# A change to a kernel

A Trainium2 kernel in raw Bass. Each change is traced through the code before it is run; then its result is given, and at the end why.

## The inputs

From the reference program:

~~~python
D_MODEL = 1024
BATCH = 1
SEQ = 512
DEPTH = 2
LRU_WIDTH = D_MODEL
LRU_BLOCKS = 8
LRU_BLOCK_W = LRU_WIDTH // LRU_BLOCKS
CONV_W = 4
LRU_C = 8.0
MLA_HEADS = 8
QK_NOPE = 128
QK_ROPE = 64
QK_HEAD = QK_NOPE + QK_ROPE
V_HEAD = D_MODEL // MLA_HEADS
Q_RANK = 256
KV_RANK = 128
ROPE_THETA = 10000.0
Q_BLOCK = 128
D_FF = -(-8 * D_MODEL // (3 * 256)) * 256
EPS = 1e-6
D_IN = LRU_WIDTH + Q_RANK + KV_RANK + QK_ROPE + 2 * D_MODEL
IN_SPLIT_POINTS = (LRU_WIDTH,
                   LRU_WIDTH + Q_RANK,
                   LRU_WIDTH + Q_RANK + KV_RANK,
                   LRU_WIDTH + Q_RANK + KV_RANK + QK_ROPE,
                   LRU_WIDTH + Q_RANK + KV_RANK + QK_ROPE + D_MODEL)
DEPTH_2 = 1
D_MIX = D_MODEL
MLSTM_WIDTH = D_MIX // 2
MLSTM_HEADS = 4
MLSTM_HEAD_DIM = MLSTM_WIDTH // MLSTM_HEADS
MLSTM_CHUNK = 64
CONV_WIDTH = 4
POOL_WIDTH = D_MIX - MLSTM_WIDTH
POOL_WINDOWS = (2, 4, 8, 16)
POOL_GROUPS = len(POOL_WINDOWS)
N_EXPERTS = 32
TOP_K = 4
def setup_inputs(seed=0):
    out = dict(first_inputs(seed))
    for name, value in second_inputs(seed + 1).items():
        if name != "x":
            out[name + "_2"] = value
    return out
def setup_inputs(seed=0):
    import zlib
    import numpy as np
    out = dict(_drawn_inputs(seed))
    spreads = {}
    factors = {'lru_ba': 8.0,
     'lru_bx': 4.388,
     'q_norm_g': 8.0,
     'kv_norm_g': 5.631,
     'ig_b_2': 64.0,
     'b_gate_2': 8.0,
     'b_up_2': 24.771,
     'b_down_2': 8.0,
     'head_norm_g_2': 2.855}
    for name, (base, spread) in spreads.items():
        noise = np.random.default_rng([zlib.crc32(name.encode()), seed]).standard_normal(out[name].shape)
        drawn = base * np.exp(spread * noise) if base else spread * noise
        out[name] = __import__('jax').numpy.asarray(drawn.astype(out[name].dtype))
    for name, factor in factors.items():
        out[name] = (out[name] * factor).astype(out[name].dtype)
    return out
~~~

## The kernel

This version passes the check below. Parts that the changes do not touch are left out, as marked.

~~~python
from contextlib import ExitStack
import numpy as np
import concourse.bass as bass
from concourse import mybir
F32 = mybir.dt.float32
F32R = mybir.dt.float32r
BF16 = mybir.dt.bfloat16
I32 = mybir.dt.int32
U32 = mybir.dt.uint32
ACT = mybir.ActivationFunctionType
ALU = mybir.AluOpType
AX = mybir.AxisListType
P = 128
D = 1024
S = 512
KD = D // P
NT = S // P
DEPTH = 2
HEADS = 8
NOPE, ROPE = 128, 64
QR, KVR = 256, 128
DFF = 2816
NF = DFF // P // 2
C_Q = D
C_KV = D + QR
C_KR = C_KV + KVR
C_GA = C_KR + ROPE
C_GB = C_GA + D
KB = 1024
LRU_C = 8.0
V_BADA, V_CW, V_CB, V_BA, V_BX, V_AP, V_QG, V_KVG = 0, 48, 80, 88, 96, 104, 112, 114
V_FIN, NVEC = 115, 123
K_ID, K_J2, K_ONE = 0, 128, 256
K_INVF, K_SG, K_PH, K_E6, K_E5, K_MOD = 384, 385, 386, 387, 388, 389
K_KEPT = 390
K_MASK, K_TRI, K_LT = 390, 518, 646
K_INV, K_I32, K_I48 = 774, 790, 822
K_I64 = 892
NK = 1020
RAW_SLOTS, W_SLOTS = 4, 3
ADA_CHUNKS = 6 * D // 256
SLOT = 2048
class Signals:
    def __init__(self, nc, ctx, names, at, tag=""):
        self.sem = {n: ctx.enter_context(nc.semaphore(n + tag)) for n in names.split()}
        self.count = {n: 0 for n in self.sem}
        self.at, self.known = at, dict(at)
    def inc(self, name, number=None, also=(), n=1):
        self.count[name] += n
        for key in [(name, number), *also]:
            self.at[key] = (name, self.count[name])
        return self.sem[name], n
    def event(self, name, number=None):
        sem, value = self.known[name, number] if self.known else (next(iter(self.sem)), 1)
        return self.sem[sem], value
    def last(self, name):
        return self.sem[name], self.count[name]
FIRST_ADA = 8
OWN_AFTER = [("kv", 0)] + [("ga", i) for i in range(4)] + [("gb", i) for i in range(4)] + [("out", i) for i in range(3)] + [("fi", j) for j in range(1, 5)]
NEXT_AFTER = [("fi", j) for j in range(5, NF)] + [("fo", j) for j in range(KD)] + [("fi", NF + j) for j in range(1, NF)]
# ... lines 61 to 76 left out
W_CHUNKS = [c for c in layer_chunks(1) if c[2]]
W_INDEX = {(k, i): n for n, (k, i, _) in enumerate(W_CHUNKS)}
class Part:
    def __init__(self, sg, l, chunks, prev, used, hi):
        self.sg, self.l, self.chunks, self.prev, self.used, self.hi = sg, l, chunks, prev, used, hi
        self.pieces = [c for c in chunks if c[2]]
        self.position = {c[:2]: n for n, c in enumerate(chunks)}
        self.ada = [c[:2] for c in chunks if not c[2]]
        self.ada_after = {chunks[n - 1][:2]: self.ada.index(c[:2]) for n, c in enumerate(chunks) if not c[2]}
        self.raw_from = prev.raw_from + len(prev.chunks) if prev else 0
        self.w_from = prev.w_from + len(prev.pieces) if prev else 0
    def raw(self, n):
        return (n + self.raw_from) % RAW_SLOTS
    def w(self, n):
        return (n + self.w_from) % W_SLOTS
    def raw_free(self, n):
        if n >= RAW_SLOTS:
            return [self.sg.event(self.used, n - RAW_SLOTS)]
        return [self.prev.sg.event(self.prev.used, len(self.prev.chunks) + n - RAW_SLOTS)] if self.prev else []
    def w_free(self, n):
        if n >= W_SLOTS:
            return [self.sg.event("w_used", n - W_SLOTS)]
        return [self.prev.sg.event("w_used", len(self.prev.pieces) + n - W_SLOTS)] if self.prev else []
def high(act, m, L, n):
    kind, i, _ = L.pieces[n]
    c, size = L.position[kind, i], FLOATS.get(kind, SLOT)
    act.wait_ge(*L.sg.event("raw", c))
    for e in L.w_free(n):
        act.wait_ge(*e)
    act.activation(m["WHI"][:, L.w(n), 0:size], m["RAW"][:, L.raw(c), 0:size], ACT.Copy).then_inc(*L.sg.inc(L.hi, n))
def low(v, m, L, n):
    kind, i, _ = L.pieces[n]
    c, size = L.position[kind, i], FLOATS.get(kind, SLOT)
    v.wait_ge(*L.sg.event(L.hi, n))
    v.tensor_tensor(m["WLO"][:, L.w(n), 0:size], m["RAW"][:, L.raw(c), 0:size],
                    m["WHI"].bitcast(F32)[:, L.w(n), 0:size], ALU.subtract).then_inc(*L.sg.inc(L.used, c, also=[("w", n)]))
AHEAD = 2
GROUPS_OF = {"lru": 2, "q": 2, "kv": 2, "ga": 2, "gb": 2, "uq": 0, "ukv": 8, "out": 2, "fi": 2, "fo": 1}
def first_groups():
    first, g = {}, 0
    for kind, i, _ in W_CHUNKS:
        first[kind, i] = g
        g += GROUPS_OF[kind]
    return first
FIRST_GROUP = first_groups()
GROUPS = sum(GROUPS_OF[kind] for kind, _, _ in W_CHUNKS)
assert GROUPS % 4 == 0
P_AT = [0, 128, 384, 768]
T_AT = [0, 512, 896, 1152]
def split3(pe, out, lhi, llo, rhi, rlo, start, stop):
    pe.matmul(out, lhi, rhi, start=start, stop=False)
    pe.matmul(out, lhi, rlo, start=False, stop=False)
    return pe.matmul(out, llo, rhi, start=False, stop=stop)
def column_sums(pe, out, sq, one, first, last):
    for t in range(NT):
        ins = pe.matmul(out[:, t:t + 1], sq[:, t * P:(t + 1) * P], one[:, 0:1], start=first and t == 0, stop=last, skip_group_check=True)
    return ins
def spread(pe, out, cols, ident):
    for t in range(NT):
        ins = pe.matmul(out[:, t * P:(t + 1) * P], cols[:, t:t + 1].broadcast_to([P, P]), ident, start=True, stop=True)
    return ins
# ... lines 138 to 155 left out
LAYER_SIGNALS = """step_act step_dve raw_in0 raw_in1 raw_in2 raw_in3 vec_in lruw_in raw_used w_hi pe_step
# ... lines 157 to 159 left out
    sg, l = L.sg, L.l
# ... lines 161 to 215 left out
def score_bank(b, q):
    w = (q + 1) * P
    return {3: b[0][:, 0:w], 2: b[1][:, 0:w], 0: b[1][:, 384:512], 1: b[2][:, 0:w]}[q]
Q_ORDER = (1, 0, 2, 3)
FLOATS = {"fo": NF * P}
SCALE = (NOPE + ROPE) ** -0.5
def layer_act(act, L, after, start, m, b):
    K, X, HH, sg = m["K"], m["X"], m["HH"], L.sg
    fed = [AHEAD if L.prev else 0]
    def feed(upto):
        while fed[0] <= min(upto, len(W_CHUNKS) - 1):
            high(act, m, L, fed[0])
            fed[0] += 1
    def square(t, k):
        if (t, k) >= (1, 2):
            act.wait_ge(*sg.event("sq_used", (t, k - 2) if k >= 2 else (t - 1, KD - 2 + k)))
        act.activation(m["sq"][:, k % 2, :], X[:, k, :], ACT.Square).then_inc(*sg.inc("act_sq", (t, k)))
        if t == 2 and L.l == DEPTH - 1:
            if k >= 2:
                act.wait_ge(*sg.event("sqg_used", k - 2))
            act.activation(m["sqg"][:, k % 2, :], X[:, k, :], ACT.Square, scale=m["vec"][:, V_FIN + k:V_FIN + k + 1]).then_inc(*sg.inc("act_sq", ("g", k)))
# ... lines 237 to 334 left out
    def rounded(h):
        act.wait_ge(*sg.event("y", h))
        act.activation(m["yh"][:, h, :], m["ya"][:, h, :], ACT.Copy).then_inc(*sg.inc("act_hi", ("y", h)))
# ... lines 338 to 398 left out
    K, X, HH, HL, vec, mod, sg = m["K"], m["X"], m["HH"], m["HL"], m["vec"], m["mod"], L.sg
# ... lines 400 to 416 left out
    def feed(upto):
        while nw[0] <= min(upto, len(W_CHUNKS) - 1):
            if not L.chunks[fed[0]][2]:
                ada()
                continue
            low(v, m, L, nw[0])
            nw[0] += 1
            fed[0] += 1
    def modulate(bank, lo, hi, *also):
        v.tensor_tensor(mod[:, lo:hi], bank[:, lo:hi], vec[:, V_BADA + lo:V_BADA + hi], ALU.add).then_inc(*sg.inc("step_dve"))
        v.wait_ge(*sg.last("step_dve"))
        for a, e, x, op in ((8, 16, 1.0, ALU.add), (16, 24, 0.5, ALU.mult), (32, 40, 1.0, ALU.add)):
            a, e = max(a, lo), min(e, hi)
            if a < e:
                v.tensor_scalar(mod[:, a:e], mod[:, a:e], x, None, op).then_inc(*sg.inc("step_dve"))
                v.wait_ge(*sg.last("step_dve"))
        v.nop().then_inc(*sg.inc("ada_out", lo, also=also))
# ... lines 434 to 554 left out
    def low_y(h):
        v.wait_ge(*sg.event("act_hi", ("y", h)))
        v.tensor_tensor(m["yl"][:, h, :], m["ya"][:, h, :], f(m["yh"])[:, h, :], ALU.subtract).then_inc(*sg.inc("dve_lo", ("y", h), also=[("yl", h)]))
# ... lines 558 to 605 left out
        for src, dst, key, used, number, squared in sets:
# ... lines 607 to 614 left out
    def residual(kind, i, count, gain, also=()):
        g = FIRST_GROUP[kind, i]
        for j in range(count):
            k = (i * count + j) % KD
            v.wait_ge(*sg.event("acc", g + j))
            v.scalar_tensor_tensor(X[:, k, :], b[(g + j) % 4][:], mod[:, gain + k:gain + k + 1], X[:, k, :],
                                           ALU.mult, ALU.add).then_inc(*sg.inc("dve_free", g + j, also=[("free", g + j), *also]))
# ... lines 622 to 660 left out
def layer_pe(pe, L, m, b):
    K, HH, HL, sg = m["K"], m["HH"], m["HL"], L.sg
    one = K[:, K_ONE:K_ONE + P]
    def bank(g):
        if g >= 4:
            pe.wait_ge(*sg.event("free", g - 4))
        elif L.prev:
            pe.wait_ge(*L.prev.sg.event("free", GROUPS + g - 4))
        return b[g % 4]
    def weights(n):
        pe.wait_ge(*sg.event("w", n))
        return m["WHI"][:, L.w(n), :], m["WLO"][:, L.w(n), :]
    def stat(t):
        k = KD - 1
        both = t == 2 and L.l == DEPTH - 1
        pe.wait_ge(*sg.event("summed", (t, k - 1)))
        column_sums(pe, b[4][:, 0:NT], m["sums"], one, True, False)
        if both:
            pe.wait_ge(*sg.event("summed", ("g", k - 1)))
            column_sums(pe, b[5][:, 0:NT], m["sumg"], one, True, False)
        pe.wait_ge(*sg.event("act_sq", (t, k)))
        ins = column_sums(pe, b[4][:, 0:NT], m["sq"][:, k % 2, :], one, False, True)
        if both:
            ins.then_inc(*sg.inc("pe_step", also=[("sums", t)]))
            pe.wait_ge(*sg.event("act_sq", ("g", k)))
            ins = column_sums(pe, b[5][:, 0:NT], m["sqg"][:, k % 2, :], one, False, True)
        ins.then_inc(*sg.inc("pe_step", also=[("sq_used", (t, k)), ("stat", t)]))
    def root(t):
        pe.wait_ge(*sg.event("rc", t))
        spread(pe, b[4], m["rc"], K[:, K_ID:K_ID + P]).then_inc(*sg.inc("pe_step", also=[("spread", t)]))
    def ada_columns(kind, i):
        r = L.ada_after.get((kind, i))
        if r is None:
            return
        which, chunk = L.ada[r]
        if which == "own" and r == 0:
            pe.wait_ge(*sg.event("act_out", ("lru_tanh", 3)))
        pe.wait_ge(*sg.event("ada_acc", r))
        for j in range(2):
            c = 2 * chunk + j
            ins = pe.matmul(b[7 if which == "own" else 6][:, c:c + 1], m["acc"][:, r % 2, j * P:(j + 1) * P], one[:, 0:1], start=True, stop=True)
        ins.then_inc(*sg.inc("pe_step", also=[("ada_col", r)]))
    def dense(kind, i, xh=HH, xl=HL, norm=None):
        n, g = W_INDEX[kind, i], FIRST_GROUP[kind, i]
        hi, lo = weights(n)
        for j in range(2):
            out = bank(g + j)
            for k in range(KD):
                c = k * 256 + j * P
                if norm is not None and j == 0:
                    pe.wait_ge(*sg.event("hl", (norm, k)))
                ins = split3(pe, out[:], hi[:, c:c + P], lo[:, c:c + P], xh[:, k, :], xl[:, k, :], k == 0, k == KD - 1)
            ins.then_inc(*sg.inc("pe_step", also=[("acc", g + j), *([("w_used", n)] if j else [])]))
        ada_columns(kind, i)
    def gates(i):
        pe.wait_ge(*sg.event("lruw_in", 1))
        if i:
            pe.wait_ge(*sg.event("act_out", ("lru_tanh", i - 1)))
        for n in range(2):
            blk = 2 * i + n
            pe.wait_ge(*sg.event("xc", blk))
            for g in range(2):
                ins = pe.matmul(b[4 + 2 * n + g][:], m["lruw"][:, 8 * g + blk, :], m["xc"][:, blk % 4, :], start=True, stop=True)
        ins.then_inc(*sg.inc("pe_step", also=[("gate_pre", i)]))
# ... lines 725 to 734 left out
    pe.wait_ge(*sg.event("act_sq", "qkv"))
    pe.matmul(b[4][:], one, m["sq2"][:, 0, :], start=True, stop=False)
    pe.matmul(b[4][:], one, m["sq2"][:, 1, :], start=False, stop=True)
    pe.matmul(b[5][:], one, m["ti"][:, 0, :], start=True, stop=True).then_inc(*sg.inc("pe_step", also=[("stat", "qkv")]))
    dense("ga", 1)
# ... lines 740 to 749 left out
        ins = split3(pe, out[:], m["ckvh"][:, tok], m["ckvl"][:, tok], ukv_hi[:, c:c + 512], ukv_lo[:, c:c + 512], True, True)
# ... lines 751 to 756 left out
    for h in range(-2, HEADS):
        if 0 <= h + 1 < HEADS:
# ... lines 759 to 761 left out
            for q in Q_ORDER:
# ... lines 763 to 765 left out
                tok = slice(q * P, (q + 1) * P)
                pe.matmul(s, m["qn"][:, a % 2, tok], m["kn"][:, a % 2, 0:w], start=True, stop=False)
                pe.matmul(s, m["qa"][:, a % 2, tok], m["Kp"][:, 0:w], start=False, stop=False)
                ins = pe.matmul(s[:, q * P:w], m["idb"][:], m["maskb"][:], start=False, stop=True)
                ins.then_inc(*sg.inc("pe_step", also=[("s", 4 * a + q), *([("s", 4 * a)] if q == 2 else [])]))
        if h + 2 < HEADS:
# ... lines 772 to 829 left out
ADA_DVE = [i for i in range(FIRST_ADA) if i % 3]
START_SIGNALS = "st_sq st_stat st_x st_k st_c st_pos st_dve st_xt st_ev st_sin st_eva st_ada " + " ".join(f"st_w{i}" for i in range(FIRST_ADA))
def start_program(engine, who, sg, m, b, W):
    K = m["K"]
# ... lines 834 to 925 left out
TWO_PI = (6.28125, 0.0019350051879882812, 3.019915981956753e-07)
def tensors(nc, ctx):
    m = {}
    def at(name, kib, shape, dtype=F32):
        m[name] = nc.alloc_sbuf_tensor_at(name, [shape[0], *shape[1:]], dtype, offset=BASE + int(kib * KB))
    at("X", 0, [P, KD, S])
    at("RAW", 16, [P, RAW_SLOTS, SLOT])
    at("WHI", 48, [P, W_SLOTS, SLOT], F32R)
    at("WLO", 72, [P, W_SLOTS, SLOT], F32R)
    at("ada0", 96, [P, 4, SLOT])
    at("ada1", 144, [P, 4, SLOT])
    at("HH", 96, [P, KD, S], F32R)
    at("HL", 112, [P, KD, S], F32R)
# ... lines 939 to 985 left out
    at("K", 202.125, [P, K_KEPT])
    up = lambda size: (size + 31) // 32 * 32
    o = up(int(202.125 * KB) + K_KEPT * 4)
    mix_tensors(at, o)
    moe_tensors(at)
    for name, n, dt in (("vec", NVEC, F32), ("mod", 48, F32), ("acc", 512, F32), ("idb", P, BF16), ("maskb", P, BF16),
# ... lines 992 to 998 left out
        if name == "mx":
            at("warm", o / KB, [P, 1])
        o += up(n * (2 if dt == BF16 else 4))
    assert BASE + o <= 229368, o
    return m
BASE = 16512
def program(nc, W, at):
    with ExitStack() as ctx:
        m = tensors(nc, ctx)
        b = [ctx.enter_context(nc.psum_tensor(f"bank{i}", [P, 512], F32)) for i in range(8)]
# ... lines 1009 to 1019 left out
        W = dict(W, h2tok=nc.dram_tensor("h2_by_token", (S, D), F32).ap(),
                 ybuf=nc.dram_tensor("expert_results", ((MAXB + 1) * BLK, D), F32).ap(),
                 terms=nc.dram_tensor("bias_terms", (3, 96, D), BF16).ap())
        arrived, go = [ctx.enter_context(nc.semaphore(n)) for n in ("arrived", "go")]
        zeroed, cleared = [ctx.enter_context(nc.semaphore(n)) for n in ("zeroed", "cleared")]
        block = ctx.enter_context(nc.Block())
        def phase_end(eng, n):
            eng.drain().then_inc(arrived, 1)
            eng.wait_ge(go, n)
        def gather(sp):
            sp.wait_ge(arrived, 4)
            sp.sem_clear(arrived)
            sp.nop().then_inc(go, 1)
        def blocks(eng, who):
            eng.wait_ge(*route.event("bei"))
            return eng.value_load(m["bei"][0:1, NB:NB + 1], min_val=1, max_val=MAXB)
        def zero_results(pool, first, count):
            with pool.Fori(0, count) as i:
                rows = W["ybuf"][bass.ds((first + i) * BLK, BLK), :].rearrange("t (h n d) -> (t h) n d", h=2, d=P)
                zero = m["zero"][:].rearrange("p (o d) -> p o d", o=1).broadcast_to([P, NT, P])
                pool.dma_start(rows, zero).then_inc(zeroed, 16)
# ... lines 1041 to 1058 left out
        def _(sp):
            start_program(sp, "sp", start, m, b, W)
            for l in range(DEPTH):
                layer_loads(sp, layers[l], start, m, W)
            mix_program(sp, "sp", mixed, m, b, W)
            route_program(sp, "sp", route, m, b, W, moe, mix)
            moe_sp(sp, moe, m, W, blocks(sp, "sp"))
            gather(sp)
            final_program(sp, "sp", final, m, W, moe)
        @block.scalar
        def _(act):
            phases_of(act, "act", lambda e, L, after: layer_act(e, L, after, start, m, b), lambda e, n: moe_act(e, moe, m, b, W, n))
        @block.vector
        def _(v):
            phases_of(v, "dve", lambda e, L, after: layer_dve(e, L, after, start, m, b), lambda e, n: moe_dve(e, moe, m, b, n))
        @block.tensor
        def _(pe):
            phases_of(pe, "pe", lambda e, L, after: layer_pe(e, L, m, b), lambda e, n: moe_pe(e, moe, m, b, n))
        @block.gpsimd
        def _(pool):
            phases_of(pool, "pool", None, lambda e, n: moe_pool(e, moe, m, W, n))
        moe.close()
def constants():
    K = np.zeros((P, NK), np.float32)
# ... lines 1083 to 1099 left out
def columns(v):
    return np.ascontiguousarray(np.asarray(v).reshape(-1, P).T)
def layer_vectors(i, l):
    parts = [i["b_ada"][l], i["conv_w"][l], i["conv_b"][l], i["lru_ba"][l], i["lru_bx"][l], i["lru_a_param"][l],
             i["q_norm_g"][l], i["kv_norm_g"][l], i["final_norm_g"]]
    return np.concatenate([columns(p) for p in parts], axis=1)
def block_vectors(i):
    v = np.zeros((P, NV2), np.float32)
    for at, name in ((V2_FIN, "final_norm_g"), (V2_N1, "norm1_g_2"), (V2_CW, "conv_w_2"), (V2_HN, "head_norm_g_2"),
                     (V2_PS, "pool_scale_2"), (V2_N2, "norm2_g_2")):
# ... lines 1110 to 1118 left out
def head_selectors():
    return np.repeat(np.eye(MH, dtype=np.float32), P, axis=1)
MH, MD = 4, 128
V_COL = MD + 1
EXPERTS, TOP = 32, 4
BLK = 64
MAXB = S * TOP // BLK + EXPERTS
MIN_BLOCKS = S * TOP // BLK
V2_FIN, V2_N1, V2_CW, V2_HN, V2_PS, V2_N2, V2_IG, V2_FG, V2_TOK, V2_PM, V2_HALF = 0, 8, 16, 48, 52, 56, 64, 65, 66, 70, 71
NV2 = 72
MIX_CHUNKS = ([("gate", 0)] + [("qk", i) for i in range(4)] + [("v", i) for i in range(2)]
              + [("u", i) for i in range(2)] + [("o", i) for i in range(2)] + [("out", i) for i in range(4)])
BESIDE = [[("u", 0), ("u", 1)], [("u", 2), ("pool", 0), ("pool", 1), ("u", 3)], [("o", 0), ("pool", 2), ("o", 1)], [("o", 2), ("o", 3), ("pool", 3)]]
BESIDE_AT = {x: n for n, x in enumerate(sum(BESIDE, []))}
MIX_GROUPS = {"gate": 2, "qk": 2, "v": 4, "o": 2, "u": 2, "out": 2}
MIX_COLUMN = {"gate": 2048, "qk": 0, "v": 1024, "o": 1536, "u": 2056}
MIX_AT = {c: n for n, c in enumerate(MIX_CHUNKS)}
def mix_groups():
    first, g = {}, 0
    for c in MIX_CHUNKS:
        first[c] = g
        g += MIX_GROUPS[c[0]]
    return first
MIX_FIRST = mix_groups()
MIX_SIGNALS = """mix_act mix_dve mix_pe mix_raw0 mix_raw1 mix_raw2 mix_raw3 mix_used mix_hi mix_gain mix_small mix_free_act
    mix_free_dve mix_out_act mix_out_dve mix_router mix_bias mix_split mix_terms"""
def mix_program(engine, who, L, m, b, W):
    sg = L.sg
# ... lines 1147 to 1149 left out
    CC = len(MIX_CHUNKS)
    if who == "sp":
        sp = engine
# ... lines 1153 to 1188 left out
    if who == "act":
        act = engine
        fed = [AHEAD]
        def feed(upto):
            while fed[0] <= min(upto, CC - 1):
                high(act, m, L, fed[0])
                fed[0] += 1
# ... lines 1196 to 1242 left out
        def rounded_pool(j):
            act.wait_ge(*sg.event("emptied", ("pool", j)))
            act.activation(HH[:, 4 + j, :], m["yp"][:, j, :], ACT.Copy).then_inc(*sg.inc("mix_out_act", also=[("yph", j)]))
        act.wait_ge(*sg.event("gcol"))
        for h in range(MH):
            act.wait_ge(*sg.event("shift", h))
            for s in range(4):
                w, n = (4 - s) * P, 4 * h + s
                if n >= 2:
                    act.wait_ge(*sg.event("pm", n - 2))
                gate = m["gcol"][:, 4 * s + h:4 * s + h + 1]
                ins = act.activation(m["dec"][:, s % 2, 0:P], b[3][:, s * P:(s + 1) * P], ACT.Exp, bias=gate)
                if s < 3:
                    ins = act.activation(m["dec"][:, s % 2, P:w], b[2][:, (s + 1) * P:S], ACT.Exp, bias=gate)
                ins.then_inc(*sg.inc("mix_out_act", also=[("dec", n)]))
            feed(MIX_AT["o", 0] + h)
# ... lines 1259 to 1277 left out
        def square(k):
            act.wait_ge(*sg.event("x2", k))
            if k >= 2:
                act.wait_ge(*sg.event("rsq_used", k - 2))
            act.activation(m["sq"][:, k % 2, :], X[:, k, :], ACT.Square).then_inc(*sg.inc("mix_out_act", also=[("rsq", k)]))
# ... lines 1283 to 1289 left out
    if who == "dve":
        v = engine
        fed = [AHEAD]
        def feed(upto):
            while fed[0] <= min(upto, CC - 1):
                low(v, m, L, fed[0])
                fed[0] += 1
# ... lines 1297 to 1331 left out
        for n, (kind, i) in enumerate(MIX_CHUNKS):
            feed(n + 2)
            g = MIX_FIRST[kind, i]
            if kind == "gate":
                v.wait_ge(*sg.event("acc", g))
                v.tensor_scalar(row(0), b[g % 4][0:4, :], vec[0:4, V2_IG:V2_IG + 1], None, ALU.add).then_inc(*sg.inc("mix_free_dve", also=[("free", g)]))
# ... lines 1338 to 1342 left out
                v.tensor_tensor(row(1), row(5), row(3), ALU.max).then_inc(*sg.inc("mix_out_dve", also=[("row_abs", None)]))
# ... lines 1344 to 1355 left out
                    v.scalar_tensor_tensor(pre, pad[:, 3:3 + S], cw(3), pre, ALU.mult, ALU.add).then_inc(*sg.inc("mix_out_dve", also=[("pre", blk)]))
# ... lines 1357 to 1377 left out
                v.tensor_tensor(row(1), row(4), row(5), ALU.add).then_inc(*sg.inc("mix_out_dve", also=[("row_m", None)]))
# ... lines 1379 to 1391 left out
        def scores(h, s):
            w, n = (4 - s) * P, 4 * h + s
            v.wait_ge(*sg.event("dec", n))
            v.wait_ge(*sg.event("sc", n))
            if h and s == 0:
                v.wait_ge(*sg.event("numden", h - 1))
            pm = m["pm"][:, T_AT[s]:T_AT[s] + w]
            v.scalar_tensor_tensor(pm, score_place(b, s), 0.25 * MD ** -0.5, m["dec"][:, s % 2, 0:w], ALU.mult, ALU.mult).then_inc(*sg.inc("mix_out_dve", also=[("pm", n)]))
# ... lines 1400 to 1414 left out
            v.tensor_tensor(pl[:, 0:w], pl[:, 0:w], u[:, 16:16 + w], ALU.subtract).then_inc(*sg.inc("mix_out_dve", also=[("pooled", gi)]))
# ... lines 1416 to 1475 left out
        def add_square(k):
            v.wait_ge(*sg.event("rsq", k))
            if k > 1:
                v.wait_ge(*sg.event("summed", k - 1))
            before = m["sq"][:, 0, :] if k == 1 else m["sums"][:]
            v.tensor_tensor(m["sums"][:], before, m["sq"][:, k % 2, :], ALU.add).then_inc(
                *sg.inc("mix_out_dve", also=[("summed", k), ("rsq_used", k), *([("rsq_used", 0)] if k == 1 else [])]))
# ... lines 1483 to 1491 left out
    if who == "pe":
        pe = engine
        def root(t):
            pe.wait_ge(*sg.event("rc", t))
            spread(pe, b[4 + t], m["rc2" if t else "rc"], K[:, K_ID:K_ID + P]).then_inc(*sg.inc("mix_pe", also=[("spread", t)]))
        root(0)
        root(1)
        def bank(g):
            if g >= 4:
                pe.wait_ge(*sg.event("free", g - 4))
            else:
                pe.wait_ge(*L.prev.sg.event("free", GROUPS + g - 4))
            return b[g % 4]
        def scored(k):
            pe.wait_ge(*sg.event("x2", k))
            for t in range(NT):
                pe.matmul(b[4 + t][:, 0:EXPERTS], X[:, k, t * P:(t + 1) * P], m["wr"][:, k, :], start=(k == 0), stop=(k == KD - 1), skip_group_check=True)
        def squares(of, last):
            for t in range(NT):
                ins = pe.matmul(b[4 + t][:, EXPERTS:EXPERTS + 1], of[:, t * P:(t + 1) * P], one[:, 0:1], start=False, stop=last, skip_group_check=True)
            return ins
        def weights(kind, i):
            n = MIX_AT[kind, i]
            pe.wait_ge(*sg.event("w", n))
            return m["WHI"][:, L.w(n), :], m["WLO"][:, L.w(n), :]
        for kind, i in MIX_CHUNKS[:MIX_AT["u", 0]]:
            n, g = MIX_AT[kind, i], MIX_FIRST[kind, i]
            hi, lo = weights(kind, i)
            for j in range(MIX_GROUPS[kind]):
                o = bank(g + j)
                for k in range(KD):
# ... lines 1523 to 1526 left out
                    else:
                        c = k * 256 + j * (4 if kind == "gate" else P)
                        if n == 0 and j == 0:
                            pe.wait_ge(*sg.event("hl", k))
# ... lines 1531 to 1555 left out
        def shift(h):
# ... lines 1557 to 1564 left out
            pe.matmul(b[2][:], sel, m["rnm"][0:4, :], start=True, stop=True)
            pe.matmul(b[3][:], sel, m["rnm"][0:4, :], start=True, stop=False)
            for s in range(4):
                ins = pe.matmul(b[3][:, s * P:(s + 1) * P], m["maskb"][:], m["idb"][:], start=False, stop=s == 3)
            ins.then_inc(*sg.inc("mix_pe", also=[("shift", h)]))
        def score(h, s):
            if 4 * h + s >= 2:
                pe.wait_ge(*sg.event("pm", 4 * h + s - 2))
            pe.matmul(score_place(b, s), m["qk"][:, 4 + h, s * P:(s + 1) * P], m["qk"][:, h, s * P:S], start=True, stop=True).then_inc(*sg.inc("mix_pe", also=[("sc", 4 * h + s)]))
        def numden(h, q):
            if h and q == 0:
                pe.wait_ge(*sg.event("hc", h - 1))
            pe.wait_ge(*sg.event("pm", 4 * h + q))
            for s in range(q + 1):
                at = T_AT[s] + (q - s) * P
                ins = pe.matmul(b[6 + q // 2][:, (q % 2) * V_COL:(q % 2 + 1) * V_COL], m["pm"][:, at:at + P], m["v2"][:, s, h, :],
                                start=(s == 0), stop=(s == q))
            if q == 3:
                ins.then_inc(*sg.inc("mix_pe", also=[("numden", h)]))
# ... lines 1584 to 1615 left out
        def turn(h):
            pe.wait_ge(*sg.event("hn_act", h))
            pe.wait_ge(*sg.event("hn_dve", h))
            for q in range(4):
                ins = pe.transpose(b[4 + h][:, q * P:(q + 1) * P], m["hc"][:, h, q * P:(q + 1) * P], ident)
            ins.then_inc(*sg.inc("mix_pe", also=[("turned", h)]))
# ... lines 1622 to 1638 left out
        pe.wait_ge(*sg.event("summed", KD - 2))
        squares(m["sums"], False)
        pe.wait_ge(*sg.event("rsq", KD - 1))
        squares(m["sq"][:, (KD - 1) % 2, :], True).then_inc(*sg.inc("mix_pe", also=[("logits", None)]))
def score_place(b, s):
    return [b[4][:], b[5][:, 0:3 * P], b[4][:, 0:2 * P], b[5][:, 3 * P:S]][s]
# ... lines 1645 to 1661 left out
    at("pl", 198.125, [P, 2, S])
    o = tail
    for name, shape in (("vec2", [P, NV2]), ("gg", [P, KD]), ("tri", [P, P]), ("inv", [P, 16]), ("gcol", [P, 32]), ("st6", [P, 4, 6]), ("mv", [P, 16, 2]), ("dnc", [P, 16]), ("vv", [P, 16]), ("rs16", [P, 16]),
                        ("wr", [P, KD, EXPERTS]), ("brow", [P, EXPERTS])):
        at(name, o / KB, shape)
        size = 4
        for n in shape[1:]:
            size *= n
        o += (size + 31) // 32 * 32
    assert o <= tail + 2720, o - tail
ROUTE_SIGNALS = """ro_small ro_bp ro_act ro_dve ro_pe ro_pool ro_store ro_step"""
NB = MAXB + 1
MOE_SLOTS = 12
MAGIC = 12582912.0
DOWN = 1 / 128 - 1 / 2
UP = DOWN + 63 / 64
MOE_CHUNKS = [(w, c) for w in ("gate", "up", "down") for c in range(4)]
MOE_SIGNALS = "mo_gain mo_last mo_first mo_act mo_dve mo_pe mo_down mo_idx mo_x mo_y " + " ".join(f"mo_raw{c}" for c in range(MOE_SLOTS))
MOE_SEEDED = ("mo_act", "mo_dve", "mo_pe", "mo_down", "mo_x", "mo_y")
class LoopSignals(Signals):
    def total(self, sem):
        return self.known.get(("total", sem), ("", 1))[1]
    def value(self, name, number=None):
        return self.known.get((name, number), ("", 1))[1]
    def close(self):
        for sem, count in self.count.items():
            self.at["total", sem] = (sem, count)
    def event(self, name, number=None, loop=None, back=0):
        if not self.known:
            return self.sem["mo_pe"], loop + 1
        sem, value = self.known[name, number]
        total = self.total(sem)
        return self.sem[sem], loop * total + (value + total * ((sem in MOE_SEEDED) - back))
def route_program(engine, who, sg, m, b, W, mo, mix):
    K, X, vec = m["K"], m["X"], m["vec2"]
    one = K[:, K_ONE:K_ONE + P]
    ident = K[:, K_ID:K_ID + P]
    if who == "sp":
        sp = engine
        sp.wait_ge(*mix.event("out", KD - 1))
        for dst, src in ((m["lt"][:], W["consts"][:, K_LT:K_LT + P]), (m["i32"][:], W["consts"][:, K_I32:K_I32 + EXPERTS]),
                         (m["i48"][:], W["consts"][:, K_I48:K_I48 + NB + 1]), (m["i64"][:], W["consts"][:, K_I64:K_I64 + P])):
            sp.dma_start(dst, src).then_inc(*sg.inc("ro_small", also=[("rsmall", None)], n=16))
        sp.wait_ge(*mix.event("terms"))
        sp.dma_start(m["bp"][:].rearrange("r (w n) -> r w n", w=3), W["terms"].rearrange("w r n -> r w n")).then_inc(*sg.inc("ro_bp", also=[("bp", None)], n=16))
        for c in range(MOE_SLOTS):
            if c == MOE_SLOTS - 1:
                sp.wait_ge(*mix.event("logits"))
            moe_load(sp, m, W, c, 0).then_inc(mo.sem["mo_first"], 16)
        sp.wait_ge(mo.sem["mo_first"], 16 * MOE_SLOTS)
        sp.wait_ge(*sg.event("bei"))
        return
    if who == "act":
        act = engine
        act.wait_ge(*mix.event("logits"))
        for t in range(NT):
            ins = act.activation(m["rs4"][:, t:t + 1], b[4 + t][:, EXPERTS:EXPERTS + 1], ACT.Sqrt, bias=K[:, K_E5:K_E5 + 1], scale=1.0 / D)
        ins.then_inc(*sg.inc("ro_act", "root", also=[("root", None)]))
        act.wait_ge(*sg.event("rstd"))
# ... lines 1721 to 1734 left out
    if who == "dve":
# ... lines 1736 to 1789 left out
        v.wait_ge(*sg.last("ro_step"))
        v.tensor_copy(m["bei"][:, 0:NB], be[0:1, 0:NB])
        v.tensor_copy(m["bed"][:, 1:NB + 1], be[0:1, 0:NB])
        v.memset(m["bed"][:, 0:1], 0)
        v.tensor_scalar(m["fresh"][:, 0:1], be[0:1, 0:1], 0.0, None, ALU.not_equal)
        v.tensor_tensor(m["fresh"][:, 1:NB], be[0:1, 1:NB], be[0:1, 0:NB - 1], ALU.not_equal)
        v.memset(m["freshd"][:, 0:1], 0)
        v.tensor_scalar(m["freshd"][:, 1:2], be[0:1, 0:1], 0.0, None, ALU.not_equal)
        v.tensor_tensor(m["freshd"][:, 2:NB + 1], be[0:1, 1:NB], be[0:1, 0:NB - 1], ALU.not_equal)
        v.tensor_copy(m["bei"][:, NB:NB + 1], incl[0:1, 31:32]).then_inc(*sg.inc("ro_dve", also=[("bei", None)]))
        v.tensor_tensor(excl, incl, nb, ALU.subtract).then_inc(*sg.inc("ro_step"))
        v.wait_ge(*sg.last("ro_step"))
# ... lines 1802 to 1840 left out
        v.memset(m["hh"][:], 0.0)
        v.tensor_tensor(m["xT"][:], b[7][:].rearrange("p (k n) -> p k n", k=NT), m["n2x"][:], ALU.mult)
        v.drain().then_inc(mo.sem["mo_dve"], mo.total("mo_dve"))
    if who == "pe":
        pe = engine
        pe.nop().then_inc(mo.sem["mo_pe"], mo.total("mo_pe"))
        pe.nop().then_inc(mo.sem["mo_down"], 2 * mo.total("mo_down"))
        for g in range(8):
            if g >= 4:
# ... lines 1850 to 1856 left out
        M = lambda t: m["M"][:, t * 32:t * 32 + 32]
        for t in range(NT):
            o = b[6][:, t * 32:t * 32 + 32]
            for u in range(t):
                pe.matmul(o, one, M(u), start=(u == 0), stop=False)
            pe.matmul(o, m["lt"][:], M(t), start=(t == 0), stop=True)
        for t in range(NT):
# ... lines 1864 to 1883 left out
    if who == "pool":
        pool = engine
        pool.wait_ge(*sg.event("tokcol"))
        pool.wait_ge(*sg.event("stored"))
        pool.wait_ge(*sg.event("tg", 7))
        pool.indirect_dma_start(m["xg"][:], None, W["h2tok"].rearrange("s (h n) -> (s h) n", h=2),
                                bass.IndirectOffsetOnAxis(m["tokcol"][:, 0:1], 0)).then_inc(mo.sem["mo_x"], 16)
        pool.wait_ge(mo.sem["mo_x"], 16)
        pool.nop().then_inc(*sg.inc("ro_pool", "x0", also=[("x0", None)]))
        pool.wait_ge(*sg.event("tx0"))
def moe_load(sp, m, W, c, e):
    w = W[f"w_{MOE_CHUNKS[c][0]}_2"][0][e].rearrange("(k p) n -> p k n", p=P)
    a = MOE_CHUNKS[c][1]
    return sp.dma_start(m["ring"][:, c, :].rearrange("p (k n) -> p k n", k=2), w[:, 2 * a:2 * a + 2, :])
def moe_sp(sp, sg, m, W, count):
    def load(c, e):
        return moe_load(sp, m, W, c, e)
    def loads(i, experts, fresh, chunks):
        e = sp.value_load(m[experts][0:1, bass.ds(i, 1)], min_val=0, max_val=EXPERTS - 1)
        new = sp.value_load(m[fresh][0:1, bass.ds(i, 1)], min_val=0, max_val=1)
        with sp.If(new == 1):
            for c in chunks:
                sp.wait_ge(*sg.event("used", c, loop=i, back=1))
                load(c, e).then_inc(*sg.inc(f"mo_raw{c}", also=[("raw", c)], n=16))
        with sp.If(new == 0):
            for c in chunks:
                sp.wait_ge(*sg.event("used", c, loop=i, back=1)).then_inc(sg.sem[f"mo_raw{c}"], 16)
    with sp.Fori(0, count) as i:
        loads(i, "bei", "fresh", range(0, 8))
        loads(i, "bed", "freshd", range(8, 12))
    e = sp.value_load(m["bed"][0:1, bass.ds(count, 1)], min_val=0, max_val=EXPERTS - 1)
    new = sp.value_load(m["freshd"][0:1, bass.ds(count, 1)], min_val=0, max_val=1)
    with sp.If(new == 1):
        for c in range(8, 12):
            sp.wait_ge(*sg.event("used", c, loop=count, back=1))
            load(c, e).then_inc(sg.sem[f"mo_raw{c}"], 16)
    with sp.If(new == 0):
        for c in range(8, 12):
            sp.wait_ge(*sg.event("used", c, loop=count, back=1)).then_inc(sg.sem[f"mo_raw{c}"], 16)
    sp.wait_ge(sg.sem["mo_y"], count * 32 + 64)
    sp.dma_start(m["gf"][:], W["normf_g_2"].rearrange("(o d) -> o d", o=1).broadcast_to([P, D])).then_inc(sg.sem["mo_gain"], 16)
def moe_act(act, sg, m, b, W, count):
    def store(i, h):
        return act.dma_start(W["ybuf"][bass.ds(i * BLK, BLK), h * 512:(h + 1) * 512], m["ysb"][h * BLK:(h + 1) * BLK, :])
    act.nop().then_inc(sg.sem["mo_y"], 32)
    with act.Fori(0, count) as i:
        act.wait_ge(*sg.event("gc", loop=i))
        act.activation(m["th"][:], m["gc"][:], ACT.Tanh, scale=SWIGLU_ALPHA / 2).then_inc(*sg.inc("mo_act", also=[("th", None)]))
        act.wait_ge(*sg.event("hturned", loop=i))
        act.activation(m["hT"][:], b[6][:], ACT.Copy, scale=0.5).then_inc(*sg.inc("mo_act", also=[("hT", None)]))
        act.wait_ge(*sg.event("y", loop=i))
        act.wait_ge(*sg.event("stored", loop=i, back=1))
# ... lines 1936 to 1939 left out
    act.wait_ge(sg.sem["mo_last"], 1)
    act.activation(m["hT"][:], b[6][:], ACT.Copy, scale=0.5).then_inc(sg.sem["mo_last"], 1)
    act.wait_ge(sg.sem["mo_last"], 3)
    act.wait_ge(*sg.event("stored", loop=count, back=1))
# ... lines 1944 to 1947 left out
def moe_dve(v, sg, m, b, count):
    gc, uc, th, hh = m["gc"][:], m["uc"][:], m["th"][:], m["hh"][:]
    with v.Fori(0, count) as i:
# ... lines 1951 to 1953 left out
        v.tensor_scalar(uc, b[1][:], SWIGLU_LIMIT, -SWIGLU_LIMIT, ALU.min, ALU.max).then_inc(*sg.inc("mo_dve", also=[("uc", None)]))
        v.tensor_tensor(m["xT"][:], b[7][:].rearrange("p (k n) -> p k n", k=NT), m["n2x"][:], ALU.mult).then_inc(*sg.inc("mo_dve", also=[("xT", None)]))
        v.tensor_scalar(m["sel"][:], m["pmb"][:], m["bef"][0:96, bass.ds(i + 1, 1)], None,
                        ALU.is_equal).then_inc(*sg.inc("mo_dve", also=[("sel", None)]))
        v.wait_ge(*sg.event("uc", loop=i))
        v.scalar_tensor_tensor(uc, uc, 1.0, gc, ALU.add, ALU.mult).then_inc(*sg.inc("mo_dve", also=[("up", None)]))
        v.wait_ge(*sg.event("up", loop=i))
        v.wait_ge(*sg.event("th", loop=i))
        v.scalar_tensor_tensor(hh, th, 1.0, uc, ALU.add, ALU.mult).then_inc(*sg.inc("mo_dve", also=[("hh", None)]))
        v.wait_ge(*sg.event("seld_used", loop=i))
        v.tensor_scalar(m["seld"][:], m["pmb"][:], m["bef"][0:96, bass.ds(i, 1)], None,
                        ALU.is_equal).then_inc(*sg.inc("mo_dve", also=[("seld", None)]))
def moe_pe(pe, sg, m, b, count):
    ident = m["K"][:, K_ID:K_ID + P]
    def halves(h):
        return slice(h * BLK, (h + 1) * BLK)
    def bias(out, sel, w):
        for h in range(2):
            pe.matmul(out[halves(h), :], sel, m["bp"][:, w * D + h * 512:w * D + (h + 1) * 512], start=True, stop=False)
    def products(c, out, xT):
        a = MOE_CHUNKS[c][1]
        for k in (2 * a, 2 * a + 1):
            for h in range(2):
                at = (k % 2) * D + h * 512
                ins = pe.matmul(out[halves(h), :], xT[:, k % 4, halves(k // 4)], m["ring"][:, c, at:at + 512], start=False, stop=k == KD - 1)
        return ins
    def turn(out, src):
        for k in range(4):
            ins = pe.transpose(out[:, k * P:(k + 1) * P], src[:, k * P:(k + 1) * P], ident)
        return ins
    def gate_up(i, first=False):
        def done(key, *keys):
            return (sg.sem["mo_pe"], 1) if first else sg.inc("mo_pe", also=[key, *keys])
        pe.wait_ge(*sg.event("xT", loop=i, back=1))
        pe.wait_ge(*sg.event("sel", loop=i, back=1))
        pe.wait_ge(*sg.event("gc", loop=i, back=1))
        bias(b[0], m["sel"][:], 0)
        for c in range(4):
            pe.wait_ge(*sg.event("raw", c, loop=i))
            products(c, b[0], m["xT"]).then_inc(*done(("used", c), *[("g", None)] * (c == 3)))
        pe.wait_ge(*sg.event("hT", loop=i, back=1))
        if first:
            pe.wait_ge(*sg.event("g", loop=i))
            pe.nop().then_inc(sg.sem["mo_pe"], 1)
        else:
            pe.wait_ge(*sg.event("hh", loop=i, back=1))
            turn(b[6], m["hh"]).then_inc(*done(("hturned", None)))
        pe.wait_ge(*sg.event("gathered", loop=i))
        turn(b[7], m["xg"]).then_inc(*done(("xturned", None)))
        pe.wait_ge(*sg.event("uc", loop=i, back=1))
        bias(b[1], m["sel"][:], 1)
        for c in range(4, 8):
            pe.wait_ge(*sg.event("raw", c, loop=i))
            products(c, b[1], m["xT"]).then_inc(*done(("used", c), *[("u", None)] * (c == 7)))
    gate_up(0, True)
    with pe.Fori(1, count) as i:
        gate_up(i)
        pe.wait_ge(*sg.event("ycopy", loop=i, back=1))
        pe.wait_ge(*sg.event("seld", loop=i, back=1))
        pe.wait_ge(*sg.event("hT", loop=i))
        bias(b[2], m["seld"][:], 2)
        for c in range(8, 12):
            pe.wait_ge(*sg.event("raw", c, loop=i))
            products(c, b[2], m["hT"]).then_inc(*sg.inc("mo_down", also=[("used", c)] + [("seld_used", None)] * (c == 8) + [("y", None)] * (c == 11)))
    pe.wait_ge(*sg.event("hh", loop=count, back=1))
    pe.wait_ge(*sg.event("hT", loop=count, back=1))
    turn(b[6], m["hh"]).then_inc(sg.sem["mo_last"], 1)
    pe.wait_ge(*sg.event("ycopy", loop=count, back=1))
    pe.wait_ge(*sg.event("seld", loop=count, back=1))
    bias(b[2], m["seld"][:], 2)
    pe.wait_ge(sg.sem["mo_last"], 2)
    for c in range(8, 12):
        pe.wait_ge(*sg.event("raw", c, loop=count))
        ins = products(c, b[2], m["hT"])
    ins.then_inc(sg.sem["mo_last"], 1)
def moe_pool(pool, sg, m, W, count):
    with pool.Fori(0, count) as i:
        pool.wait_ge(*sg.event("xturned", loop=i, back=1))
        pool.tensor_copy(m["idx"][:], m["tokcol"][:, bass.ds(i + 1, 1)]).then_inc(sg.sem["mo_idx"], 1)
        pool.wait_ge(sg.sem["mo_idx"], 1)
        pool.indirect_dma_start(m["xg"][:], None, W["h2tok"].rearrange("s (h n) -> (s h) n", h=2),
                                bass.IndirectOffsetOnAxis(m["idx"][:, 0:1], 0)).then_inc(*sg.inc("mo_x", also=[("gathered", None)], n=16))
        pool.sem_clear(sg.sem["mo_idx"])
FINAL_SIGNALS = "fi_g0 fi_g1 fi_g2 fi_g3  fi_dve fi_act fi_out fi_step"
def final_program(engine, who, sg, m, W, mo):
    if who == "sp":
        for t in range(NT):
            engine.wait_ge(*sg.event("done", t))
            engine.dma_start(W["out"][0, t * P:(t + 1) * P, :], m["ot"][:, t, :]).then_inc(sg.sem["fi_out"], 16)
        engine.wait_ge(sg.sem["fi_out"], 16 * NT)
# ... lines 2044 to 2048 left out
    if who == "dve":
        v = engine
        def norm(t):
            v.wait_ge(*sg.event("root", t))
            v.reciprocal(m["fs"][:, t:t + 1], m["fs"][:, t:t + 1]).then_inc(*sg.inc("fi_step"))
            v.wait_ge(*sg.last("fi_step"))
            v.scalar_tensor_tensor(m["ot"][:, t, :], m["x2t"][:, t, :], m["fs"][:, t:t + 1], m["gf"][:], ALU.mult, ALU.mult).then_inc(*sg.inc("fi_dve", ("done", t), also=[("done", t)]))
        v.wait_ge(mo.sem["mo_gain"], 16)
        for t in range(NT):
# ... lines 2058 to 2074 left out
SWIGLU_LIMIT, SWIGLU_ALPHA = 7.0, 1.702
def moe_tensors(at):
# ... lines 2077 to 2082 left out
    for base, names in ((88, (("oh", [P, TOP, P]), ("L", [P, P]), ("M", [P, P]), ("sr", [P, P]), ("pr", [P, P]), ("rk", [P, P]),
                              ("rb", [P, P]), ("i64", [P, P]), ("lt", [P, P]))),
                        (198, (("mxm", [P, 32]), ("mi", [P, 32], U32), ("mif", [P, 32]), ("nmx", [P, 4]), ("gs", [P, 4]),
                               ("pk", [P, 16]), ("bk", [P, 16]), ("df", [P, 16]), ("dest", [P, 16], U32), ("gates", [P, 16]),
                               ("cnt", [P, 32]), ("nb", [P, 32]), ("incl", [P, 32]), ("excl", [P, 32]), ("i32", [P, 32]),
                               ("bef", [P, NB + 1]), ("bei", [1, NB + 1], I32), ("fresh", [1, NB + 1], I32), ("i48", [P, NB + 1]), ("rs4", [P, 4]),
                               ("bed", [1, NB + 1], I32), ("freshd", [1, NB + 1], I32), ("tokcol", [P, NB + 1], U32), ("idx", [P, 1], U32),
                               ("fs", [P, 4])))):
        o = base * KB
        for name, shape, *dt in names:
            at(name, o / KB, shape, *dt)
            size = 4
            for n in shape[1:]:
                size *= n
            o += (size + 31) // 32 * 32
        assert o <= {88: 94, 198: 202.125}[base] * KB, (base, o / KB)
    at("ring", 100, [P, MOE_SLOTS, SLOT])
    for n, name in enumerate(("xg", "ysb", "xT", "hT", "gc", "th", "uc", "hh")):
        at(name, 2 * n, [P, NT, P] if name in ("xT", "hT") else [P, S])
    at("cntc", 197, [32, 1])
    at("nbc", 197.125, [32, 1])
    at("nbf", 197.25, [32, 1])
    at("cmp", 197.375, [32, NB + 1])
    at("sel", 196, [96, BLK], BF16)
    at("seld", 196.25, [96, BLK], BF16)
    at("pmb", 196.5, [96, BLK], BF16)
    at("fy", 100, [P, 16, D])
    at("gf", 48, [P, D])
    at("ot", 168, [P, NT, D])
    at("fq", 184, [P, 2, D])
AS_THEY_ARE = ["x", "positions", "w_ada", "w_in", "lru_wa", "lru_wx", "w_uq", "w_ukv", "w_out", "w_ffn_in", "w_ffn_out",
               "w_in_2", "w_out_2", "pool_w_2", "w_router_2", "b_router_2", "w_gate_2", "b_gate_2", "w_up_2", "b_up_2",
               "w_down_2", "b_down_2", "normf_g_2"]
def kernel(**inputs):
# ... lines 2117 to 2123 left out
    at = {}
    for _ in range(2):
        nc = _bacc.Bacc("TRN2", target_bir_lowering=False, num_devices=1)
        W = {n: nc.dram_tensor(n, a.shape, mybir.dt.from_np(a.dtype), kind="ExternalInput").ap() for n, a in arrays.items()}
        W["out"] = nc.dram_tensor("out", (1, S, D), F32, kind="ExternalOutput").ap()
# ... lines 2129 to 2132 left out
~~~

## The check

Each version is built for the chip and then run in the instruction-level simulator with its race detector on. The run must end, and the outputs must be finite and agree with the reference within bounds. A version can fail by a data race, a semaphore race, a deadlock, NaN or inf, wrong values, a read of memory that it has not written, or a refusal by the build. The simulator fills memory that was never written with NaN and refuses most reads of bytes that still belong to an earlier tile. The race detector takes semaphore waits and drains, with what follows from them, as order. Queue order serves between TensorE's matmuls and transposes, except in the row-tile case below; on another engine it does not order a compute instruction's write after an earlier compute instruction's read, whatever the distance. It also counts as data races, when nothing orders them, two engines on one PSUM bank and 32-partition quadrant, reads included; two matmuls from different row tiles of one tiling mode into one bank and quadrant; and two Pool instructions in which different Q7 cores both read or both write the same 16 partitions, the cores being counted from each operand's start partition. A wait on an engine's compute instruction covers its earlier compute instructions. Most reads of SBUF or PSUM bytes last written under another tensor's name are refused, padding included.

## Change 1, to the kernel above

~~~diff
--- before.py
+++ after.py
@@ -1671,11 +1671,12 @@
     assert o <= tail + 2720, o - tail
 ROUTE_SIGNALS = """ro_small ro_bp ro_act ro_dve ro_pe ro_pool ro_store ro_step"""
 NB = MAXB + 1
-MOE_SLOTS = 12
+MOE_SLOTS = 24
 MAGIC = 12582912.0
 DOWN = 1 / 128 - 1 / 2
 UP = DOWN + 63 / 64
-MOE_CHUNKS = [(w, c) for w in ("gate", "up", "down") for c in range(4)]
+MOE_CHUNKS = [(w, k) for w in ("gate", "up", "down") for k in range(KD)]
+UP_FROM, DOWN_FROM = KD, 2 * KD
 MOE_SIGNALS = "mo_gain mo_last mo_first mo_act mo_dve mo_pe mo_down mo_idx mo_x mo_y " + " ".join(f"mo_raw{c}" for c in range(MOE_SLOTS))
 MOE_SEEDED = ("mo_act", "mo_dve", "mo_pe", "mo_down", "mo_x", "mo_y")
 class LoopSignals(Signals):
@@ -1705,7 +1706,7 @@
         sp.wait_ge(*mix.event("terms"))
         sp.dma_start(m["bp"][:].rearrange("r (w n) -> r w n", w=3), W["terms"].rearrange("w r n -> r w n")).then_inc(*sg.inc("ro_bp", also=[("bp", None)], n=16))
         for c in range(MOE_SLOTS):
-            if c == MOE_SLOTS - 1:
+            if c == MOE_SLOTS - 2:
                 sp.wait_ge(*mix.event("logits"))
             moe_load(sp, m, W, c, 0).then_inc(mo.sem["mo_first"], 16)
         sp.wait_ge(mo.sem["mo_first"], 16 * MOE_SLOTS)
@@ -1893,8 +1894,7 @@
         pool.wait_ge(*sg.event("tx0"))
 def moe_load(sp, m, W, c, e):
     w = W[f"w_{MOE_CHUNKS[c][0]}_2"][0][e].rearrange("(k p) n -> p k n", p=P)
-    a = MOE_CHUNKS[c][1]
-    return sp.dma_start(m["ring"][:, c, :].rearrange("p (k n) -> p k n", k=2), w[:, 2 * a:2 * a + 2, :])
+    return sp.dma_start(m["ring"][:, c, :], w[:, MOE_CHUNKS[c][1], :])
 def moe_sp(sp, sg, m, W, count):
     def load(c, e):
         return moe_load(sp, m, W, c, e)
@@ -1909,16 +1909,16 @@
             for c in chunks:
                 sp.wait_ge(*sg.event("used", c, loop=i, back=1)).then_inc(sg.sem[f"mo_raw{c}"], 16)
     with sp.Fori(0, count) as i:
-        loads(i, "bei", "fresh", range(0, 8))
-        loads(i, "bed", "freshd", range(8, 12))
+        loads(i, "bei", "fresh", range(0, DOWN_FROM))
+        loads(i, "bed", "freshd", range(DOWN_FROM, MOE_SLOTS))
     e = sp.value_load(m["bed"][0:1, bass.ds(count, 1)], min_val=0, max_val=EXPERTS - 1)
     new = sp.value_load(m["freshd"][0:1, bass.ds(count, 1)], min_val=0, max_val=1)
     with sp.If(new == 1):
-        for c in range(8, 12):
+        for c in range(DOWN_FROM, MOE_SLOTS):
             sp.wait_ge(*sg.event("used", c, loop=count, back=1))
             load(c, e).then_inc(sg.sem[f"mo_raw{c}"], 16)
     with sp.If(new == 0):
-        for c in range(8, 12):
+        for c in range(DOWN_FROM, MOE_SLOTS):
             sp.wait_ge(*sg.event("used", c, loop=count, back=1)).then_inc(sg.sem[f"mo_raw{c}"], 16)
     sp.wait_ge(sg.sem["mo_y"], count * 32 + 64)
     sp.dma_start(m["gf"][:], W["normf_g_2"].rearrange("(o d) -> o d", o=1).broadcast_to([P, D])).then_inc(sg.sem["mo_gain"], 16)
@@ -1971,11 +1971,9 @@
         for h in range(2):
             pe.matmul(out[halves(h), :], sel, m["bp"][:, w * D + h * 512:w * D + (h + 1) * 512], start=True, stop=False)
     def products(c, out, xT):
-        a = MOE_CHUNKS[c][1]
-        for k in (2 * a, 2 * a + 1):
-            for h in range(2):
-                at = (k % 2) * D + h * 512
-                ins = pe.matmul(out[halves(h), :], xT[:, k % 4, halves(k // 4)], m["ring"][:, c, at:at + 512], start=False, stop=k == KD - 1)
+        k = MOE_CHUNKS[c][1]
+        for h in range(2):
+            ins = pe.matmul(out[halves(h), :], xT[:, k % 4, halves(k // 4)], m["ring"][:, c, h * 512:(h + 1) * 512], start=False, stop=k == KD - 1)
         return ins
     def turn(out, src):
         for k in range(4):
@@ -1988,9 +1986,9 @@
         pe.wait_ge(*sg.event("sel", loop=i, back=1))
         pe.wait_ge(*sg.event("gc", loop=i, back=1))
         bias(b[0], m["sel"][:], 0)
-        for c in range(4):
+        for c in range(UP_FROM):
             pe.wait_ge(*sg.event("raw", c, loop=i))
-            products(c, b[0], m["xT"]).then_inc(*done(("used", c), *[("g", None)] * (c == 3)))
+            products(c, b[0], m["xT"]).then_inc(*done(("used", c), *[("g", None)] * (c == UP_FROM - 1)))
         pe.wait_ge(*sg.event("hT", loop=i, back=1))
         if first:
             pe.wait_ge(*sg.event("g", loop=i))
@@ -2002,9 +2000,9 @@
         turn(b[7], m["xg"]).then_inc(*done(("xturned", None)))
         pe.wait_ge(*sg.event("uc", loop=i, back=1))
         bias(b[1], m["sel"][:], 1)
-        for c in range(4, 8):
+        for c in range(UP_FROM, DOWN_FROM):
             pe.wait_ge(*sg.event("raw", c, loop=i))
-            products(c, b[1], m["xT"]).then_inc(*done(("used", c), *[("u", None)] * (c == 7)))
+            products(c, b[1], m["xT"]).then_inc(*done(("used", c), *[("u", None)] * (c == DOWN_FROM - 1)))
     gate_up(0, True)
     with pe.Fori(1, count) as i:
         gate_up(i)
@@ -2012,9 +2010,9 @@
         pe.wait_ge(*sg.event("seld", loop=i, back=1))
         pe.wait_ge(*sg.event("hT", loop=i))
         bias(b[2], m["seld"][:], 2)
-        for c in range(8, 12):
+        for c in range(DOWN_FROM, MOE_SLOTS):
             pe.wait_ge(*sg.event("raw", c, loop=i))
-            products(c, b[2], m["hT"]).then_inc(*sg.inc("mo_down", also=[("used", c)] + [("seld_used", None)] * (c == 8) + [("y", None)] * (c == 11)))
+            products(c, b[2], m["hT"]).then_inc(*sg.inc("mo_down", also=[("used", c)] + [("seld_used", None)] * (c == DOWN_FROM) + [("y", None)] * (c == MOE_SLOTS - 1)))
     pe.wait_ge(*sg.event("hh", loop=count, back=1))
     pe.wait_ge(*sg.event("hT", loop=count, back=1))
     turn(b[6], m["hh"]).then_inc(sg.sem["mo_last"], 1)
@@ -2022,7 +2020,7 @@
     pe.wait_ge(*sg.event("seld", loop=count, back=1))
     bias(b[2], m["seld"][:], 2)
     pe.wait_ge(sg.sem["mo_last"], 2)
-    for c in range(8, 12):
+    for c in range(DOWN_FROM, MOE_SLOTS):
         pe.wait_ge(*sg.event("raw", c, loop=count))
         ins = products(c, b[2], m["hT"])
     ins.then_inc(sg.sem["mo_last"], 1)
@@ -2096,7 +2094,7 @@
                 size *= n
             o += (size + 31) // 32 * 32
         assert o <= {88: 94, 198: 202.125}[base] * KB, (base, o / KB)
-    at("ring", 100, [P, MOE_SLOTS, SLOT])
+    at("ring", 100, [P, MOE_SLOTS, D])
     for n, name in enumerate(("xg", "ysb", "xT", "hT", "gc", "th", "uc", "hh")):
         at(name, 2 * n, [P, NT, P] if name in ("xT", "hT") else [P, S])
     at("cntc", 197, [32, 1])
~~~

### Trace

1. The hunks, in order.
 - Constants: `MOE_SLOTS` 12 to 24, and `MOE_CHUNKS` becomes (weight, k) for k in 0..7. `UP_FROM`=8 and `DOWN_FROM`=16 are new. The names `mo_raw0..23` follow from `MOE_SLOTS`.
 - `route_program` sp: the wait on `logits` moves from c==11 to c==22.
 - `moe_load`: one row block of [128, 1024] per DMA.
 - `moe_sp`: ranges 0..15 and 16..23 in the loop, and 16..23 in the tail.
 - `products`: one k per chunk, two matmuls, into banks 0, 1 and 2.
 - `gate_up`, the down loop and the PE tail: new ranges, and the `g`, `u`, `seld_used` and `y` keys move.
 - `ring`: [P, 24, 1024] at 100 KiB.

2. Bytes of the ring. Old: 12 × 2048 × 4 = 98304. New: 24 × 1024 × 4 = 98304. Both cover 100 to 196 KiB, and `sel` starts at 196. Slot c now starts at 100 + 4c KiB. Gate is 100..132, up 132..164 and down 164..196, as before. `fy` (100..164), `ot` (168..184) and `fq` (184..192) therefore overlay the same weight kinds as before. No bytes are added.

3. First loads. Does any byte get overwritten earlier than before? Old slots 0..10, issued before the `logits` wait, end at 100 + 88 = 188 KiB. New slots 0..21 end at 100 + 88 = 188 KiB. Slots 22 and 23 (188..196) follow the wait, as old slot 11 did. The boundary is identical, and the protection by `("out", KD - 1)` and `logits` is unchanged. `mo_first` receives 24 × 16 = 384. The wait is `16 * MOE_SLOTS` = 384, the sum of all of them, so no partial count can pass it.

4. DMA shapes. The destination `m["ring"][:, c, :]` is [128, 1024], contiguous per partition. The source `w[:, k, :]` is [128, 1024] with row pitch 1024, at rows 128k..128k+127. Both are two-dimensional with 128 partitions outermost. The Trainium skill's rule about partitions coming from dim 0 is kept, and the descriptor count is far below 65,535 per engine. Legal.

5. Product order. Old chunk a did k = 2a and 2a+1, with offset `(k % 2) * D + h * 512`. New chunk c of a kind has k = 0..7, offset h × 512.
 - c=0: k=0, xT[:, 0, 0:64], `stop` false.
 - c=4: k=4, xT[:, 0, 64:128].
 - c=7: k=7, xT[:, 3, 64:128], `stop` true.
 - c=16 and c=23: k=0 and k=7 of down, with `hT`.

 The accumulation order over k per half is exactly the old one. Does a half bank lose its bias? `bias` still issues `start=True` for each half, on quadrants 0-1 and 2-3. The skill's PSUM page clears only the quadrants that the matmul writes, so the halves stay independent. Values agree.

6. Count of `mo_pe` per trip. `gate_up` not first: used 0..7 give 1..8 with `g`=8, `hturned`=9, `xturned`=10, and used 8..15 give 11..18 with `u`=18. Total 18. The first call increments `(mo_pe, 1)` for 8 products, one nop, one turn and 8 products, which is 18 as well. The seed is `mo.total("mo_pe")` = 18. PE's own wait on `g` at loop 0 needs 8 + 18 = 26, and seed plus eight increments is 26. It is met before the nop, so the first trip does not hang.

7. SP waits for gate and up. `used`, c, loop=i, back=1 is 18i + value + 18·(1−1).
 - i=0: at most 18, met by the seed. The slot holds expert 0 from `mo_first`, which SP has waited for, and nothing has read it.
 - i=1, c=0: 19, met by the first product of `gate_up(0)`. c=15: 36, its last.
 - i=5, c=8: 90 + 11 = 101, met in trip 4.

 Each reload of a slot thus follows the matmuls that read it. Could the increments be met out of order? The skill's tensor page has MATMULs complete in program order, so the count identifies one product.

8. `mo_down`. Per trip it is 8: used 16 is 1 with `seld_used`, and used 23 is 8 with `y`. The seed is 2 × 8 = 16. SP at i=0 waits at most 8, at i=1 at most 16, both seeded, since no down product has read the slots. At i=2, c=16 it waits 17, PE's first down product in trip 1. For DVE, `seld_used` at loop=0 is 1 + 8 = 9, met by the seed; at loop=1 it is 17, the first down bias and product done. `seld` is read only by the bias matmuls ahead of product 16, and a wait on that product covers them. Closed, and `y` at loop 1 is 8 + 8 + 8 = 24, the end of trip 1's down.

9. The `raw` semaphores. Each `mo_raw{c}` gets 16 per SP trip, by DMA or by the plain wait instruction in the other branch; the total is 16. PE at loop=i waits 16i + 16. Trip 0 is 16. Trip 1's down is 32, after SP's trips 0 and 1. The tail for down waits 16·count + 16, which SP's tail over 16..23 supplies. Can a later increment fill in for an unfinished DMA on the same semaphore? For c<16 the next load waits for a product that itself waited for this load. For c≥16, SP's trip 0 takes the plain branch because `freshd` 0 is memset to 0, and trip 1's DMA is followed by trip 2, which waits for PE's trip 1. No ambiguity.

10. Circular waits. SP's trip i asks for used 0..15 from PE trip i−1, then 16..23 from down in trip i−1. PE's trip i asks for gate and up loads of i, then down loads of i. SP issues c=0..15 before waiting on down of i−1, which PE reaches after `gate_up(i-1)`. Both engines use ascending c, so progress is available at each step. SP's exit from the route part waits for all of `mo_first`, as before.

11. Resources. Twelve semaphores are added. Visible groups: start 20, mix 19, route 8, MoE 34, final 8, plus four. The two layers' names are partly left out, with two to three lines unseen, so the sum against the 256 on the core, of which some are reserved, cannot be formed; a line holds roughly a dozen names, which may leave room. SP also has more distinct register-based wait values, 16 rather than 8 in the loop's gate and up `used` range and 8 rather than 4 in the down range; how the builder allocates those is not shown.

12. Leftover old numbers. The printed users of `MOE_CHUNKS`, `range(4)`, `range(8, 12)`, c==3, c==7, c==8 and c==11 are all converted. The omitted lines of `moe_act`, `moe_dve` and `final_program` cannot be checked, but the printed ones name `y` by key, which rebinds automatically.

13. Weighing. The ring bytes, the order of sums and the seeded counts all agree after the split. The riskiest new access is the finer reload of a 4 KiB slot while the neighbouring slot is still being read; it is closed by `sp.wait_ge(*sg.event("used", c, loop=i, back=1))` with one increment per product. The residual doubt is semaphore or register space in unseen lines. The forecast is that the version passes.

Verdict before the run: it passes the check (chance of passing: 88 in 100).

### Result

The version passed the check. It also gave the right result on a Trainium2 chip.

## Why change 1 passed

A near version failed with a data race:

~~~text
RaceCondition: Single-core race (core 0)
WRITE(ring_174) without proper synchronization with prior op READ(sq_95) which is DVE instruction #1665, but this WRITE is only synchronized with DVE instructions through #1656. The current op is SDMA packets on HWDGE queue of SP (qSPDynamicHW) engines 0,1,2,3,4,5,6,7,8,9,10,11,12,13,14,15 (#295 on engine 0).
Prior Instruction I-6738 : DVE TensorTensor wait:S[mix_out_dve]>=99 out=[dt.float32@sums_92_set:[[512, 128], [1, 512]]] in=[dt.float32@sums_92_set:[[512, 128], [1, 512]], dt.float32@sq_95_set:[[1024, 128], [1, 512]]] op=AluOpType.add  update:S[mix_out_dve]++1
[cut]
~~~

From that version to this one:

~~~diff
--- before.py
+++ after.py
@@ -1707,5 +1707,5 @@
         sp.dma_start(m["bp"][:].rearrange("r (w n) -> r w n", w=3), W["terms"].rearrange("w r n -> r w n")).then_inc(*sg.inc("ro_bp", also=[("bp", None)], n=16))
         for c in range(MOE_SLOTS):
-            if c == MOE_SLOTS - 1:
+            if c == MOE_SLOTS - 2:
                 sp.wait_ge(*mix.event("logits"))
             moe_load(sp, m, W, c, 0).then_inc(mo.sem["mo_first"], 16)
~~~

The initial ring loads could have broken most easily. They run ahead of the mixing phase's last reads, and only the slots behind the `logits` wait are held back. In the passing kernel, slots were 8 KiB from 100 KiB, and `if c == MOE_SLOTS - 1` held slot 11, bytes 188 to 196 KiB. With `at("ring", 100, [P, MOE_SLOTS, D])` a slot is 4 KiB, so the same bytes are slots 22 and 23. `if c == MOE_SLOTS - 2` puts the wait before both, leaving 0 to 21 (100 to 188 KiB) ahead as before.

The near version waited only at c = 23, so slot 22, 188 to 192 KiB, was written unheld. The message names a `ring` WRITE against a DVE TensorTensor reading `sq` and `sums`, the form of `add_square`. It does not name the slot. Slot 22 follows from the one differing line. The offset of `sq` is not printed.

The wait covers that read by a chain: DVE's `summed` at `KD - 2`, then PE's wait on it before `squares(m["sums"], False)`, then the later `squares` call that increments `logits`. The deciding rule is the check's, that the race detector takes semaphore waits, with what follows from them, as order. The code supplies the chain.

The trace in hindsight. Step 3 decided it: both layouts leave bytes up to 188 KiB ahead of the wait and 188 to 196 KiB behind it. That is precisely the line in which the near version differs. Recounted, `mo_pe` gains 18 per trip, `mo_down` 8 with a seed of 16, and `mo_first` 384, as written. Step 13 named the loop's slot reload as the riskiest access, while the near run points to the first loads that step 3 had closed. Step 11 rested on unseen signal lists and a guess at names per line, and step 12 on left-out lines. The pass settles that the semaphores and registers fit the build and that the omitted users agree.

To carry over. When a buffer is cut into smaller slots but early loads are gated by slot index, convert the gate to byte ranges before and after, and check that every slot over the still-read bytes stays behind the wait.
